# A change to a kernel

A Trainium2 kernel in raw Bass. Each change is traced through the code before it is run; then its result is given, and at the end why.

## The inputs

From the reference program:

~~~python
D_MODEL = 1024
BATCH = 1
SEQ = 1024
DEPTH = 1
MIX_WIDTH = D_MODEL // 2
HG_KEY_DIM = 128
HG_HEADS = MIX_WIDTH // HG_KEY_DIM
HG_VAL_DIM = MIX_WIDTH // HG_HEADS
HG_KEY_WIDTH = HG_HEADS * HG_KEY_DIM
HG_WIDTH = HG_HEADS * HG_VAL_DIM
HG_CHUNK = 64
DIFF_HEAD_DIM = 64
DIFF_HEADS = MIX_WIDTH // (2 * DIFF_HEAD_DIM)
DIFF_QK_WIDTH = DIFF_HEADS * 2 * DIFF_HEAD_DIM
DIFF_V_WIDTH = DIFF_HEADS * 2 * DIFF_HEAD_DIM
Q_BLOCK = 128
IN_WIDTH = 2 * HG_KEY_WIDTH + 2 * HG_WIDTH + 2 * DIFF_QK_WIDTH + 2 * DIFF_V_WIDTH + 2 * D_MODEL
RMS_EPS = 1e-6
kernel_name = "hybrid_hgrn2_diffattn_gated_block"
_drawn_inputs = setup_inputs
def setup_inputs(seed: int = 0) -> dict:
    key = jax.random.key(seed)
    ks = jax.random.split(key, 20)
    f32 = jnp.float32
    n = lambda k, shape, s: jax.random.normal(k, shape, f32) * s
    return {
        "x": n(ks[0], (BATCH, SEQ, D_MODEL), 1.0),
        "c": n(ks[1], (BATCH, D_MODEL), 1.0),
        "w_ada": n(ks[2], (DEPTH, D_MODEL, 3 * D_MODEL), D_MODEL ** -0.5),
        "b_ada": n(ks[3], (DEPTH, 3 * D_MODEL), 0.01),
        "g_pre": 1.0 + n(ks[4], (DEPTH, D_MODEL), 0.02),
        "g_post": 1.0 + n(ks[5], (DEPTH, D_MODEL), 0.02),
        "w_in": n(ks[6], (DEPTH, D_MODEL, IN_WIDTH), D_MODEL ** -0.5),
        "lb_logits": n(ks[7], (DEPTH + 1, HG_KEY_WIDTH), 0.5),
        "hg_norm_gain": 1.0 + n(ks[8], (DEPTH, HG_WIDTH), 0.02),
        "lambda_q1": n(ks[9], (DEPTH, DIFF_HEAD_DIM), 0.1),
        "lambda_k1": n(ks[10], (DEPTH, DIFF_HEAD_DIM), 0.1),
        "lambda_q2": n(ks[11], (DEPTH, DIFF_HEAD_DIM), 0.1),
        "lambda_k2": n(ks[12], (DEPTH, DIFF_HEAD_DIM), 0.1),
        "diff_norm_gain": 1.0 + n(ks[13], (DEPTH, DIFF_V_WIDTH), 0.02),
        "w_branch_a": n(ks[14], (DEPTH, HG_WIDTH, D_MODEL), HG_WIDTH ** -0.5),
        "w_branch_b": n(ks[15], (DEPTH, DIFF_V_WIDTH, D_MODEL), DIFF_V_WIDTH ** -0.5),
        "w_out": n(ks[16], (DEPTH, D_MODEL, D_MODEL), D_MODEL ** -0.5),
    }
def setup_inputs(seed=0):
    import zlib
    import numpy as np
    out = dict(_drawn_inputs(seed))
    spreads = {}
    factors = {'b_ada': 3.826,
     'g_pre': 3.243,
     'g_post': 13.595,
     'hg_norm_gain': 31.342,
     'lambda_q1': 27.691,
     'lambda_k1': 41.558,
     'lambda_k2': 37.352,
     'diff_norm_gain': 38.007,
     'lambda_q2': 8.0}
    for name, (base, spread) in spreads.items():
        noise = np.random.default_rng([zlib.crc32(name.encode()), seed]).standard_normal(out[name].shape)
        drawn = base * np.exp(spread * noise) if base else spread * noise
        out[name] = __import__('jax').numpy.asarray(drawn.astype(out[name].dtype))
    for name, factor in factors.items():
        out[name] = (out[name] * factor).astype(out[name].dtype)
    return out
~~~

## The kernel

This version passes the check below. Parts that the changes do not touch are left out, as marked.

~~~python
from contextlib import ExitStack
import numpy as np
import concourse.bass as bass
from concourse import mybir
ALU = mybir.AluOpType
ACT = mybir.ActivationFunctionType
AX_X = mybir.AxisListType.X
F32 = mybir.dt.float32
F32R = mybir.dt.float32r
I32 = mybir.dt.int32
P = 128
D = 1024
S = 1024
KT = D // P
NT = S // P
HALF = 512
HEADS = 4
MIX = 512
LEVELS = [1, 2, 4, 8, 16, 32, 64]
EPS = 1e-6
LAM_INIT = 0.8 - 0.6 * 1.0
NEG = -1e30
BIG = 2.0 ** 64
DOWN = 2.0 ** -8
UP = 2.0 ** 16
RS = 2.0 ** -12
OVER = P / (RS * 2.0 ** 128)
RS_HALF = 2.0 ** -6
HEAD_KINDS = ["f", "q", "i", "hg", "dq", "dk", "dv", "dg"]
BASE = {"q": 0, "f": 512, "i": 1024, "hg": 1536, "dq": 2048, "dk": 2560, "dv": 3072, "dg": 3584,
        "ma": 4096, "mb": 5120}
SLOTS = 2 * len(HEAD_KINDS)
ROUNDS = HEADS + 2
TILES = ROUNDS * SLOTS // 2
BY_DVE = {"hg", "dq", "dk", "dg"}
def kind_of(j):
    r, k = divmod(j, len(HEAD_KINDS))
    if r < HEADS:
        return HEAD_KINDS[k], BASE[HEAD_KINDS[k]] + P * r
    name = "ma" if r == HEADS else "mb"
    return name, BASE[name] + P * k
def dve_reads(g):
    return sum(kind_of(n // 2)[0] in BY_DVE for n in range(g))
def units(r, s, v):
    out = []
    a = r - 1
    att = 0 <= a < HEADS
    rec = r < HEADS
    if v == 0:
        if att and 2 <= s <= 9:
            out.append(("pv", a, s - 2))
        if att and s <= 7:
            out.append(("qk", a, s))
        if att and 1 <= s <= 8:
            out.append(("tr", a, 2 * (s - 1)))
        if rec:
            out += {8: [("lev", r, 4)], 9: [("lev", r, 6)], 10: [("lev", r, 8)], 11: [("vt", r, 1)], 12: [("kt", r, 1)],
                    13: [("st", r, 1)], 14: [("dvt", r, 0), ("o", r, 1)], 15: [("ssa", r, 1)]}.get(s, [])
        if att and s in (11, 12):
            out.append(("ssb", a, s - 11))
    else:
        if att and 5 <= s <= 8:
            out.append(("tr", a, 2 * (s - 1) + 1))
        if rec:
            out += {4: [("lev", r, 0)], 5: [("lev", r, 1)], 6: [("lev", r, 2)], 7: [("lev", r, 3)],
                    8: [("lev", r, 5)], 9: [("lev", r, 7)], 10: [("vt", r, 0)], 11: [("kt", r, 0)],
                    12: [("st", r, 0)], 13: [("o", r, 0)], 14: [("dvt", r, 1), ("ssa", r, 0)]}.get(s, [])
        if r >= HEADS and (r, s) != (HEADS, 0):
            out.append(("br", 0, SLOTS * (r - HEADS) + s - 1))
    return out
def all_units():
    out = [u for r in range(ROUNDS) for s in range(SLOTS) for v in range(2) for u in units(r, s, v)]
    return out + [("br", 0, 2 * SLOTS - 1)]
ORDER = all_units()
AT = {u: n for n, u in enumerate(ORDER)}
BANK_Y = {"ssa": "act", "pv": "act", "vt": "act", "kt": "act", "o": "act", "lev": "dve", "st": "dve", "br": "dve"}
BANK_X = {"tr": "act", "dvt": "act", "ssb": "act"}
O_SPLITS = {(HEADS - 1, 14): [(0, 0), (0, 2)], (HEADS - 1, 15): [(0, 1)], (HEADS, 0): [(0, 3), (0, 4)],
            (HEADS, 10): [(1, 0)], (HEADS, 11): [(1, 1)], (HEADS, 12): [(1, 2)], (HEADS, 13): [(1, 3)],
            (HEADS, 14): [(1, 4)]}
FINISH_A = [[(1, 3), (1, 4)]] * (HEADS - 1) + [[(0, 15), (1, 0)]]
FINISH_B = [(1, 13), (1, 14)]
ROOT_A = [[(1, 3), (1, 3)]] * (HEADS - 1) + [[(0, 15), (1, 0)]]
def at_end(r, s, plan):
    return [(h, n) for h in range(HEADS) for n in range(2)
            for dr, ds in [(plan[h] if isinstance(plan[0], list) else plan)[n]] if (h + dr, ds) == (r, s)]
def before(u, names):
    return sum(x[0] in names for x in ORDER[:AT[u]])
def y_act(u):
    return before(u, [k for k, e in BANK_Y.items() if e == "act"])
def y_dve(u):
    return before(u, [k for k, e in BANK_Y.items() if e == "dve"])
def x_act(u):
    return before(u, list(BANK_X))
def build(nc, x, c, w_ada, b_ada, g_pre, g_post, w_in, lb_logits, hg_norm_gain, lambda_q1, lambda_k1,
          lambda_q2, lambda_k2, diff_norm_gain, w_branch_a, w_branch_b, w_out, out):
    ctx = ExitStack()
    with ctx:
        BLOCK = 4096
        START = 16512
        def block_at(name, at, n=1, dt=F32, shape=None):
            return nc.alloc_sbuf_tensor_at(name, shape or [P, n * 1024], dt, offset=START + int(at * BLOCK))
# ... lines 103 to 116 left out
        st = block_at("st", 35)
# ... lines 118 to 120 left out
        Y_AT = [34, 36, 37, 39, 40, 41, 42, 43]
# ... lines 122 to 141 left out
        WO_AT = [38, 48, 49, 26, 27, 28, 29, 47]
# ... lines 143 to 146 left out
        def small(name, n, dt=F32):
            t = nc.alloc_sbuf_tensor_at(name, [P, n], dt, offset=small_at[0])
            small_at[0] += 4 * ((n + 7) // 8 * 8)
            return t
# ... lines 151 to 155 left out
        def col(n):
            used[0] += n
            return cols[:, used[0] - n:used[0]]
# ... lines 159 to 161 left out
        VECS = used[0]
# ... lines 163 to 168 left out
        f64_, f128_ = col(16), col(8)
        lam_sum, lam_exp, neg_lam = col(2), col(2), col(1)
        mx, nm, den, rden, c1 = col(2), col(4), col(4), col(2), col(1)
        ss_o, r_o, t_o = col(NT), col(NT), col(1)
# ... lines 173 to 176 left out
        lam_in = block_at("lam_in", 47, 1, F32, [P, 4, 64])
# ... lines 178 to 183 left out
        sig = f2
        pj = [ctx.enter_context(nc.psum_tensor(f"pj{n}", [P, HALF], F32)) for n in range(2)]
        sp = ctx.enter_context(nc.psum_tensor("sp", [P, 2, 1024], F32))
        bx = ctx.enter_context(nc.psum_tensor("bx", [P, HALF], F32))
        by = ctx.enter_context(nc.psum_tensor("by", [P, HALF], F32))
        def sem(name):
            return ctx.enter_context(nc.semaphore(name))
# ... lines 191 to 193 left out
        s_lam = sem("s_lam")
# ... lines 195 to 214 left out
        s_lamd = sem("s_lamd")
# ... lines 216 to 220 left out
        s_pa = sem("s_pa")
        s_pd = sem("s_pd")
        s_unit = {n: sem("s_u_" + n) for n in ("ssa", "pv", "tr", "ssb", "vt", "lev", "kt", "dvt", "st", "o", "br", "qk")}
        s_ya = sem("s_ya")
        s_yd = sem("s_yd")
# ... lines 226 to 236 left out
        s_oah = sem("s_oah")
# ... lines 238 to 263 left out
        s_ysum = sem("s_ysum")
# ... lines 265 to 270 left out
        def tr_count(tiles):
            h, i = divmod(tiles, NT)
            return 12 * h + i + max(0, i - 4)
        def rms_a(h):
            return stage if h < HEADS - 1 else k
        def h_part(n):
            half, kk = divmod(n, KT)
            return kk, slice(kk * S + half * HALF, kk * S + (half + 1) * HALF)
        def h_low(eng, n):
            _, ks = h_part(n)
            eng.wait_ge(s_htmp, n + 1)
            eng.wait_ge(s_hhi, n + 1)
            eng.tensor_tensor(h_lo[:, ks], h_tmp[n % 4][:, :], h_hi[:, ks].bitcast(F32), ALU.subtract).then_inc(s_h[n % 2], 1)
        @block.sync
        def _(sp_):
            def load_w(j):
                _, base = kind_of(j)
                if j >= 2:
                    sp_.wait_ge(s_wlo, j - 1)
                sp_.dma_start(w_raw[j % 2][:, :].rearrange("p (k n) -> p k n", k=KT),
                              w_in_v[:, :, base:base + P]).then_inc(s_w[j % 2], 16)
            def load_wb(m):
                b, mm = divmod(m, KT)
                if m:
                    sp_.wait_ge(s_wblo, m)
                else:
                    sp_.wait_ge(s_yd, y_dve(("st", HEADS - 1, 0)))
                src = (w_branch_a if b == 0 else w_branch_b)[0].rearrange("(k p) n -> p k n", p=P)
                sp_.dma_start(wb_raw[:, :].rearrange("p (k n) -> p k n", k=HEADS),
                              src[:, :, mm * P:(mm + 1) * P]).then_inc(s_wb, 16)
            for t in range(NT):
                sp_.dma_start(x_in[:, t * D:(t + 1) * D], x_v[t * P:(t + 1) * P, :]).then_inc(s_xl[t], 16)
                if t == 1:
                    row = 0
                    for v in (c, b_ada, g_pre, g_post, hg_norm_gain, diff_norm_gain, lb_logits):
                        rows = v.rearrange("a (k p) -> (a k) p", p=P)
                        sp_.dma_start(vec_rows[row:row + rows.shape[0], :], rows).then_inc(s_small, 16)
                        row += rows.shape[0]
            for kt_ in range(KT):
                if kt_ in (2, 3):
                    load_w(kt_ - 2)
                sp_.dma_start(ada[:, kt_ * 2 * D:(kt_ + 1) * 2 * D],
                              w_ada[0, kt_ * P:(kt_ + 1) * P, 0:2 * D]).then_inc(s_ada[kt_], 16)
            for j in range(TILES):
                if j >= 2:
                    load_w(j)
                if 2 <= j <= 4:
                    if j == 2:
                        for n in range(2):
                            sp_.wait_ge(s_h[n], KT)
                    for kt_ in range(3 * (j - 2), min(3 * (j - 1), KT)):
                        sp_.dma_start(ada_g[:, kt_ * D:(kt_ + 1) * D],
                                      w_ada[0, kt_ * P:(kt_ + 1) * P, 2 * D:3 * D]).then_inc(s_agl, 16)
                r, kk = divmod(j, 8)
                if j >= HEADS * 8:
# ... lines 326 to 348 left out
        def _(pool):
            def select(t, view, pattern, base, mult, fill, op=ALU.is_ge):
                pool.affine_select(out=view, in_=view, compare_op=op, fill=fill, base=base,
                                   pattern=pattern, channel_multiplier=mult).then_inc(s_const, 1)
                done[0] += 1
            done = [0]
            for t, v in [(ident, 0.0), (causal, 0.0), (ones, 1.0)] + [(m, 1.0) for m in masks]:
                pool.memset(t[:, :], v).then_inc(s_const, 1)
                done[0] += 1
            pool.wait_ge(s_const, done[0])
            select(ident, ident[:, :], [[-1, P]], 0, 1, 1.0, ALU.not_equal)
            select(causal, causal[:, :], [[-1, P]], 0, 1, NEG)
            for g, m in zip(LEVELS, masks):
                view = m[:, :].rearrange("p (b j) -> p b j", j=g)
                select(m, view, [[-2 * g, 64 // g], [0, g]], 0, 1, 0.0)
            pool.wait_ge(s_const, done[0])
            for g, m in zip(LEVELS, masks):
                view = m[:, :].rearrange("p (b j) -> p b j", j=g)
                select(m, view, [[2 * g, 64 // g], [0, g]], g - 1, -1, 0.0)
            for j in range(TILES):
                if j == 2:
                    for n in range(1, 2 * KT, 2):
                        h_low(pool, n)
                pool.wait_ge(s_w[j % 2], 16 * (j // 2 + 1))
                if j >= 2:
                    pool.wait_ge(s_proj, 2 * (j - 1))
                pool.tensor_copy(w_hi[j % 2][:, :], w_raw[j % 2][:, :]).then_inc(s_whi, 1)
                pool.wait_ge(s_whi, j + 1)
                pool.tensor_tensor(w_lo[j % 2][:, :], w_raw[j % 2][:, :], w_hi[j % 2][:, :].bitcast(F32),
                                   ALU.subtract).then_inc(s_wlo, 1)
        N_IDENT = 10 + 1
        N_CONST = 10 + 2 + 7 + 7
        @block.tensor
        def _(pe):
            def unit_start(u):
                if u[0] in BANK_X:
                    if x_act(u):
                        pe.wait_ge(s_xa, x_act(u))
                elif u[0] in BANK_Y:
                    if y_act(u):
                        pe.wait_ge(s_ya, y_act(u))
                    if y_dve(u):
                        pe.wait_ge(s_yd, y_dve(u))
            def unit(u):
# ... lines 393 to 463 left out
                elif name == "br":
# ... lines 465 to 468 left out
                    for h4 in range(HEADS):
# ... lines 470 to 473 left out
                        last = pe.matmul(by[:, :], wl, o_hi[b][:, os_], start=False, stop=(h4 == HEADS - 1))
                last.then_inc(s_unit[name], 1)
            pe.wait_ge(s_const, N_IDENT)
            pe.wait_ge(s_small, 7 * 16)
            pe.transpose(bx[:, 0:VECS], vec_rows[0:VECS, :], ident[0:VECS, 0:VECS]).then_inc(s_vect, 1)
            pe.wait_ge(s_const, N_CONST)
            for n in range(2 * KT):
                kk, half = n % KT, n // KT
                pe.wait_ge(s_xn, 4 * (half + 1))
                if n >= 4:
                    pe.wait_ge(s_xt, n - 3)
                if n == KT:
                    pe.wait_ge(s_acc, KT - 1)
                bank = sp[:, (n % 4) // 2, (n % 2) * HALF:(n % 2 + 1) * HALF]
                for t in range(4):
                    last = pe.transpose(bank[:, t * P:(t + 1) * P],
                                        x_in[:, (4 * half + t) * D + kk * P:(4 * half + t) * D + (kk + 1) * P], ident[:, :])
                last.then_inc(s_xtr, 1)
# ... lines 492 to 526 left out
                    last = pe.matmul(pj[g % 2][:, :], wl, h_hi[:, hs], start=False, stop=(kk == KT - 1))
                last.then_inc(s_proj, 1)
            unit(("br", 0, 2 * SLOTS - 1))
            for n in range(KT):
                bank = (bx, by)[n // 4]
                if n == 4:
                    pe.wait_ge(s_ysum, 2 * SLOTS)
                last = pe.matmul(bank[:, (n % 4) * P:(n % 4 + 1) * P], gate_col[:, n:n + 1].to_broadcast([P, P]),
                                 ident[:, :], start=True, stop=True)
            last.then_inc(s_gb, 1)
            for t in range(NT):
                if t >= 2:
                    pe.wait_ge(s_y2f, t - 1)
# ... lines 540 to 547 left out
                                             rhs[:, kk * D + n * HALF:kk * D + (n + 1) * HALF],
                                             start=(kk == 0 and lhs is yh and rhs is wo_hi),
                                             stop=(kk == KT - 1 and lhs is yl))
                last.then_inc(s_y2, 1)
        @block.scalar
        def _(act):
            for n, t in enumerate((lambda_q1, lambda_k1, lambda_q2, lambda_k2)):
                act.dma_start(lam_in[:, n, :], t.to_broadcast([P, 64])).then_inc(s_lam, 16)
            act.wait_ge(s_vec, 1)
            act.activation(c_sig, c_col, ACT.Sigmoid).then_inc(s_sigc, 1)
            act.wait_ge(s_lb, 1)
            act.activation(lb, lb_diff, ACT.Sigmoid).then_inc(s_sigc, 1)
            act.activation(one_less_lb, lb_diff, ACT.Sigmoid, scale=-1.0).then_inc(s_sigc, 1)
            for t in range(NT):
                act.wait_ge(s_xl[t], 16)
                if t:
                    act.wait_ge(s_ssx, t)
                act.activation(sq_x[:, :], x_in[:, t * D:(t + 1) * D], ACT.Square,
                               accum_out=ss_x[:, t:t + 1]).then_inc(s_ssx, 1)
            act.wait_ge(s_rx, 1)
            act.activation(r_x, r_x, ACT.Sqrt).then_inc(s_rsq, 1)
            act.wait_ge(s_rx, 2)
            for t in range(NT):
                act.activation(x_in[:, t * D:(t + 1) * D], x_in[:, t * D:(t + 1) * D], ACT.Copy,
                               scale=r_x[:, t:t + 1]).then_inc(s_xn, 1)
            for n in range(2 * KT):
                kk, half = n % KT, n // KT
                act.wait_ge(s_xtr, n + 1)
                act.activation(x_t[:, kk * S + half * HALF:kk * S + (half + 1) * HALF],
                               sp[:, (n % 4) // 2, (n % 2) * HALF:(n % 2 + 1) * HALF], ACT.Copy).then_inc(s_xt, 1)
            act.wait_ge(s_lamd, 1)
            act.activation(lam_exp, lam_sum, ACT.Exp).then_inc(s_lame, 1)
            act.wait_ge(s_mod, 1)
            act.wait_ge(s_xt, 2 * KT)
# ... lines 582 to 585 left out
            def evict(g):
                name, _ = kind_of(g // 2)
                r, s = divmod(g, SLOTS)
                src = pj[g % 2]
                ts = slice((g % 2) * HALF, (g % 2 + 1) * HALF)
                act.wait_ge(s_proj, g + 1)
                if name == "f":
                    if r:
                        act.wait_ge(s_unit["ssa"], 2 * r)
                    act.activation(f[:, ts], src[:, :], ACT.Sigmoid)
                    act.activation(k[:, ts], src[:, :], ACT.Sigmoid, scale=-1.0).then_inc(s_pa, 1)
                elif name == "q":
                    if r:
                        act.wait_ge(s_unit["o"], 2 * r)
                    act.activation(q[:, ts], src[:, :], ACT.Copy).then_inc(s_pa, 1)
                elif name == "i":
                    if r:
                        act.wait_ge(s_oah, 2 * r)
                    act.activation(stage[:, ts], src[:, :], ACT.Copy).then_inc(s_pa, 1)
                elif name == "dv":
                    act.wait_ge(s_unit["vt"], 2 * (r + 1))
                    act.activation(stage[:, ts], src[:, :], ACT.Copy).then_inc(s_pa, 1)
                elif name in ("hg", "dg"):
                    if r:
                        act.wait_ge(s_oah if name == "hg" else s_obh, 2 * r)
                    act.activation((gate_a if name == "hg" else gate_b)[:, ts], src[:, :], ACT.Sigmoid).then_inc(s_pa, 1)
                elif name == "dq":
                    if r:
                        act.wait_ge(s_unit["qk"], 16 * r)
                    else:
                        act.wait_ge(s_agd, KT)
                    for m in range(2):
                        last = act.activation(q_st[m][0:64, ts], src[64 * m:64 * m + 64, :], ACT.Copy)
                    last.then_inc(s_pa, 1)
                elif name == "dk":
                    for m in range(2):
                        act.activation(k_hh[m][0:64, ts], src[64 * m:64 * m + 64, :], ACT.Copy)
                        last = act.activation(k_hh[m][64:P, ts], src[64 * m:64 * m + 64, :], ACT.Copy)
                    last.then_inc(s_pa, 1)
                else:
                    n = g - SLOTS * HEADS
                    if n:
                        act.wait_ge(s_ysum, n)
                    else:
                        act.wait_ge(s_upd, 8 * HEADS)
                    act.activation(sig[:, :], src[:, :], ACT.Sigmoid).then_inc(s_pa, 1)
            def unit(u):
                name, h, n = u
                if name == "qk":
                    i, w = n, (n + 1) * P
                    for m in range(2):
                        no = NT * h + i
                        act.wait_ge(s_max, 2 * no + m + 1)
                        if m == 0 and no >= 2:
                            act.wait_ge(s_unit["tr"], tr_count(no - 1))
                        if m == 1 and i > 0:
                            act.wait_ge(s_comb, no)
                        if m == 1 and i == 0 and h > 0:
                            act.wait_ge(s_obh, 2 * h)
                        dst = p0[i % 2] if m == 0 else p1
                        act.activation(dst[:, 0:w], sp[:, m, 0:w], ACT.Exp, bias=nm[:, 2 * (i % 2) + m:2 * (i % 2) + m + 1],
                                       scale=0.125, accum_out=den[:, 2 * (i % 2) + m:2 * (i % 2) + m + 1]).then_inc(s_exp, 1)
                elif name == "tr":
                    i, half = divmod(n, 2)
                    w = min(4, i + 1 - 4 * half) * P
                    act.wait_ge(s_unit["tr"], before(u, ["tr"]) + 1)
                    if half == 0 and NT * h + i > 0:
                        act.wait_ge(s_unit["pv"], NT * h + i)
                    act.activation(at[:, half * HALF:half * HALF + w], bx[:, 0:w], ACT.Copy).then_inc(s_xa, 1)
                elif name == "pv":
                    act.wait_ge(s_unit["pv"], NT * h + n + 1)
                    act.activation(ob[:, h * S + n * P:h * S + (n + 1) * P], by[:, 0:P], ACT.Copy).then_inc(s_ya, 1)
                elif name == "vt":
                    act.wait_ge(s_unit["vt"], 2 * h + n + 1)
                    act.activation(v_tok[:, n * HALF:(n + 1) * HALF], by[:, :], ACT.Copy).then_inc(s_ya, 1)
                elif name == "dvt":
                    act.wait_ge(s_unit["dvt"], 2 * h + n + 1)
                    act.activation(va_tok[:, n * HALF:(n + 1) * HALF], bx[:, :], ACT.Copy).then_inc(s_xa, 1)
                elif name == "kt":
                    act.wait_ge(s_unit["kt"], 2 * h + n + 1)
                    act.activation(kt[:, n * HALF:(n + 1) * HALF], by[:, :], ACT.Copy).then_inc(s_ya, 1)
                elif name == "o":
                    act.wait_ge(s_unit["o"], 2 * h + n + 1)
                    act.activation(oa[:, h * S + n * HALF:h * S + (n + 1) * HALF], by[:, :], ACT.Copy).then_inc(s_ya, 1)
                    act.wait_ge(s_clipa, 2 * h + n + 1)
                    zs = slice(n * HALF, (n + 1) * HALF)
                    act.activation(k[:, zs], k[:, zs], ACT.Square, scale=DOWN).then_inc(s_sqa, 1)
                elif name == "ssa":
                    act.wait_ge(s_unit["ssa"], 2 * h + n + 1)
                    if h < HEADS - 1 and n == 0:
                        act.wait_ge(s_unit["dvt"], 2 * (h + 1))
                    act.activation(rms_a(h)[:, n * HALF:(n + 1) * HALF], by[:, :], ACT.Copy).then_inc(s_ya, 1)
                elif name == "ssb":
                    act.wait_ge(s_unit["ssb"], 2 * h + n + 1)
                    act.activation(p1[:, n * HALF:(n + 1) * HALF], bx[:, :], ACT.Copy).then_inc(s_xa, 1)
                elif name == "br" and n >= SLOTS and n % 2 == 1:
                    m = (n - SLOTS) // 2
                    act.wait_ge(s_ysum, n + 1)
                    act.activation(y_hi[m][:, :], y[m][:, :], ACT.Copy).then_inc(s_yhi, 1)
            def root(rv, rt, buf, h, n):
                act.wait_ge(rv, 2 * h + n + 1)
                zs = slice(n * HALF, (n + 1) * HALF)
                act.activation(buf[:, zs], buf[:, zs], ACT.Sqrt).then_inc(rt, 1)
            def wb_high(m):
                act.wait_ge(s_wb, 16 * (m + 1))
                if m:
                    act.wait_ge(s_unit["br"], 2 * m)
                act.activation(wb_hi[:, :], wb_raw[:, :], ACT.Copy).then_inc(s_wbhi, 1)
            def o_high(b, n):
                done = (s_oah, s_obh)[b]
                cut = slice(n * S, (n + 1) * S) if n < 3 else slice(3 * S + (n - 3) * HALF, 3 * S + (n - 2) * HALF)
                act.wait_ge(done, 2 * (n + 1) if n < 3 else 4 + n)
                if b == 0 and n in (0, 2):
                    act.wait_ge(s_unit["o"], 2 * HEADS)
                act.activation(o_hi[b][:, cut], (oa, ob)[b][:, cut], ACT.Copy).then_inc(s_ohi[b], 1)
            for g in range(ROUNDS * SLOTS):
                r, s = divmod(g, SLOTS)
                late = s in (1, 2)
                if g and not late:
                    evict(g - 1)
                if r >= HEADS and s % 2 == 1:
                    wb_high(KT * (r - HEADS) + s // 2)
                for u in sorted(units(r, s, 0), key=lambda u: u[0] == "qk"):
                    unit(u)
                if late:
                    evict(g - 1)
                for u in units(r, s, 1):
                    unit(u)
                for h, n in at_end(r, s, ROOT_A):
                    root(s_rva, s_rta, rms_a(h), h, n)
                for h, n in at_end(r, s, FINISH_B):
                    root(s_rvb, s_rtb, p1, h, n)
                for b, n in O_SPLITS.get((r, s), []):
                    o_high(b, n)
                if 1 <= r <= HEADS and s == 9:
# ... lines 721 to 740 left out
        def _(dve):
            seq = [0]
            def then(ins):
                seq[0] += 1
                ins.then_inc(s_dv, 1)
                dve.wait_ge(s_dv, seq[0])
            dve.wait_ge(s_vect, 1)
            dve.tensor_copy(vec_cols, bx[:, 0:VECS]).then_inc(s_vec, 1)
            dve.wait_ge(s_vec, 1)
            dve.tensor_tensor(lb_diff, lb_raw[:, 0:HEADS], lb_raw[:, HEADS:2 * HEADS], ALU.subtract).then_inc(s_lb, 1)
            dve.wait_ge(s_sigc, 1)
            then(dve.tensor_tensor(c_silu, c_col, c_sig, ALU.mult))
            dve.tensor_scalar(gain_a, gain_a, RS_HALF, None, ALU.mult)
            dve.tensor_scalar(gain_b, gain_b, (1.0 - LAM_INIT) * RS_HALF, None, ALU.mult).then_inc(s_gain, 1)
            dve.wait_ge(s_lam, 64)
            then(dve.tensor_tensor(lam_in[:, 0, :], lam_in[:, 0, :], lam_in[:, 1, :], ALU.mult))
            then(dve.tensor_tensor(lam_in[:, 2, :], lam_in[:, 2, :], lam_in[:, 3, :], ALU.mult))
            dve.reduce_sum(lam_sum[:, 0:1], lam_in[:, 0, :], AX_X)
            dve.reduce_sum(lam_sum[:, 1:2], lam_in[:, 2, :], AX_X).then_inc(s_lamd, 1)
            dve.wait_ge(s_ssx, NT)
            then(dve.tensor_scalar(ss_x, ss_x, RS / D, EPS * RS, ALU.mult, ALU.add))
            dve.reciprocal(r_x, ss_x).then_inc(s_rx, 1)
            dve.wait_ge(s_rsq, 1)
            dve.tensor_scalar(r_x, r_x, RS_HALF, None, ALU.mult).then_inc(s_rx, 1)
            for kk in range(KT):
# ... lines 766 to 769 left out
                    if kk == 0:
                        dve.tensor_scalar(acc[:, zs], row, c_silu[:, 0:1], None, ALU.mult).then_inc(s_acc, 1)
                    else:
                        dve.wait_ge(s_acc, kk)
                        dve.scalar_tensor_tensor(out=acc[:, zs], in0=row, scalar=c_silu[:, kk:kk + 1], in1=acc[:, zs],
                                                 op0=ALU.mult, op1=ALU.add).then_inc(s_acc, 1)
            dve.wait_ge(s_modp, 1)
            then(dve.tensor_tensor(mod_both, bx[:, 0:2 * KT], b_mod, ALU.add))
            dve.scalar_tensor_tensor(out=mod_s, in0=mod_1, scalar=1.0, in1=pre_col, op0=ALU.add,
                                     op1=ALU.mult).then_inc(s_mod, 1)
            dve.wait_ge(s_mod, 1)
            dve.wait_ge(s_xt, 2 * KT)
            for n in range(2 * KT):
# ... lines 783 to 795 left out
            def evict(g):
                name, _ = kind_of(g // 2)
                r, s = divmod(g, SLOTS)
                src = pj[g % 2]
                ts = slice((g % 2) * HALF, (g % 2 + 1) * HALF)
                if name == "f":
                    dve.wait_ge(s_pa, g + 1)
                    dve.tensor_scalar(f[:, ts], f[:, ts], one_less_lb[:, r:r + 1], lb[:, r:r + 1], ALU.mult, ALU.add)
                    dve.tensor_scalar(k[:, ts], k[:, ts], one_less_lb[:, r:r + 1], None, ALU.mult).then_inc(s_f, 1)
                elif name in ("hg", "dg"):
                    dve.wait_ge(s_pa, g + 1)
                    gate = gate_a if name == "hg" else gate_b
                    dve.tensor_tensor(gate[:, ts], gate[:, ts], src[:, :], ALU.mult).then_inc(s_pd, 1)
                elif name == "dq":
                    dve.wait_ge(s_pa, g + 1)
                    for m in range(2):
                        last = dve.tensor_tensor(q_st[m][64:P, ts], src[64 * m:64 * m + 64, :],
                                                 q_st[m][0:64, ts].bitcast(F32), ALU.subtract)
                    last.then_inc(s_pd, 1)
                elif name == "dk":
                    dve.wait_ge(s_pa, g + 1)
                    for m in range(2):
                        for half in range(2):
                            hp = slice(64 * half, 64 * half + 64)
                            last = dve.tensor_tensor(k_ll[m][hp, ts], src[64 * m:64 * m + 64, :],
                                                     k_hh[m][0:64, ts].bitcast(F32), ALU.subtract)
                    last.then_inc(s_pd, 1)
            fs = {1: f[:, :], 2: f2[:, :], 4: f[:, 0:256], 8: f[:, 256:384], 16: f[:, 384:448], 32: f[:, 448:480],
                  64: f64_, 128: f128_}
            def update(h, g):
                pairs = fs[g].rearrange("p (b s) -> p b s", s=2)
                qv = q[:, :].rearrange("p (b s j) -> p b s j", s=2, j=g)[:, :, 1, :]
                kv = k[:, :].rearrange("p (b s j) -> p b s j", s=2, j=g)[:, :, 0, :]
                shape = [P, 512 // g, g]
                dve.tensor_tensor(qv, qv, pairs[:, :, 0:1].to_broadcast(shape), ALU.mult)
                dve.tensor_tensor(kv, kv, pairs[:, :, 1:2].to_broadcast(shape), ALU.mult).then_inc(s_upd, 1)
            def products(g):
                pairs = fs[g].rearrange("p (b s) -> p b s", s=2)
                then(dve.tensor_tensor(fs[2 * g], pairs[:, :, 0], pairs[:, :, 1], ALU.mult))
            def unit(u):
# ... lines 836 to 845 left out
                elif name == "lev":
# ... lines 847 to 857 left out
                    else:
                        g = LEVELS[n - 2]
                        dve.wait_ge(s_upd, 8 * h + n - 1)
                        update(h, g)
                        dve.wait_ge(s_yd, y_dve(u))
                        dst = sc[:, :].rearrange("p (c b s j) -> p c b s j", c=NT, s=2, j=g)[:, :, :, 1, :]
                        mask = masks[n - 2][:, :].bitcast(I32).rearrange("p (a b j) -> p a b j", a=1, j=g)
                        src = by[:, :].rearrange("p (c b j) -> p c b j", c=NT, j=g)
                        dve.copy_predicated(dst, mask.to_broadcast([P, NT, 64 // g, g]), src).then_inc(s_yd, 1)
                        products(g)
                elif name == "st":
                    dve.wait_ge(s_unit["st"], 2 * h + n + 1)
                    if n == 0:
                        dve.wait_ge(s_upd, 8 * h + 8)
                    for cc in range(4 * n, min(4 * n + 4, NT - 1)):
                        dst, src = st[:, cc * P:(cc + 1) * P], by[:, (cc % 4) * P:(cc % 4 + 1) * P]
                        if cc == 0:
                            ins = dve.tensor_copy(dst, src)
                        else:
                            ins = dve.scalar_tensor_tensor(out=dst, in0=st[:, (cc - 1) * P:cc * P], scalar=f128_[:, cc:cc + 1],
                                                           in1=src, op0=ALU.mult, op1=ALU.add)
                        then(ins)
                    dve.tensor_copy(t_o, f128_[:, 0:1]).then_inc(s_yd, 1)
                elif name == "o":
                    dve.wait_ge(s_ya, y_act(u) + 1)
                    zs = slice(n * HALF, (n + 1) * HALF)
                    dve.tensor_scalar(k[:, zs], oa[:, h * S + n * HALF:h * S + (n + 1) * HALF], BIG, -BIG,
                                      ALU.min, ALU.max).then_inc(s_clipa, 1)
                elif name in ("ssa", "ssb"):
                    buf = rms_a(h) if name == "ssa" else p1
# ... lines 888 to 894 left out
                    dve.scalar_tensor_tensor(out=buf[:, zs], in0=buf[:, zs], scalar=OVER, in1=buf[:, zs], op0=ALU.is_gt,
                                             op1=ALU.mult).then_inc(s_rva if name == "ssa" else s_rvb, 1)
                elif name == "br":
                    m, half = divmod(n % SLOTS, 2)
                    dve.wait_ge(s_unit["br"], n + 1)
                    dve.wait_ge(s_pa, SLOTS * HEADS + n + 1)
                    ys = y[m][:, half * HALF:(half + 1) * HALF]
                    if n < SLOTS:
                        dve.tensor_tensor(ys, by[:, :], sig[:, :], ALU.mult).then_inc(s_yd, 1)
                        dve.wait_ge(s_yd, y_dve(u) + 1)
                        dve.tensor_copy(t_o, sig[:, 0:1]).then_inc(s_ysum, 1)
                    else:
                        dve.tensor_tensor(sig[:, :], by[:, :], sig[:, :], ALU.mult).then_inc(s_yd, 1)
                        dve.wait_ge(s_yd, y_dve(u) + 1)
                        dve.tensor_tensor(ys, ys, sig[:, :], ALU.add).then_inc(s_ysum, 1)
            def y_low(m):
                dve.wait_ge(s_yhi, m + 1)
                dve.tensor_tensor(y_lo[m][:, :], y[m][:, :], y_hi[m][:, :].bitcast(F32),
                                  ALU.subtract).then_inc(s_ylo, 1)
            def wb_low(m):
                dve.wait_ge(s_wbhi, m + 1)
                dve.tensor_tensor(wb_lo[:, :], wb_raw[:, :], wb_hi[:, :].bitcast(F32), ALU.subtract).then_inc(s_wblo, 1)
            def o_low(b, n):
                cut = slice(n * S, (n + 1) * S) if n < 3 else slice(3 * S + (n - 3) * HALF, 3 * S + (n - 2) * HALF)
                dve.wait_ge(s_ohi[b], n + 1)
                dve.tensor_tensor(o_lo[b][:, cut], (oa, ob)[b][:, cut], o_hi[b][:, cut].bitcast(F32),
                                  ALU.subtract).then_inc(s_olo[b], 1)
            def combine(h, i):
                w, pair = (i + 1) * P, 2 * (i % 2)
                dve.wait_ge(s_exp, 2 * (NT * h + i) + 2)
                then(dve.reciprocal(rden[:, 0:2], den[:, pair:pair + 2]))
                then(dve.tensor_tensor(c1, rden[:, 1:2], neg_lam, ALU.mult))
                then(dve.tensor_scalar(p1[:, 0:w], p1[:, 0:w], c1, None, ALU.mult))
                dve.scalar_tensor_tensor(out=p0[i % 2][:, 0:w], in0=p0[i % 2][:, 0:w], scalar=rden[:, 0:1], in1=p1[:, 0:w],
                                         op0=ALU.mult, op1=ALU.add).then_inc(s_comb, 1)
            def finish(rt, o, gain, gate, h, n, done):
                dve.wait_ge(rt, 2 * h + n + 1)
                buf = rms_a(h) if o is oa else p1
                zs = slice(n * HALF, (n + 1) * HALF)
                os_ = o[:, h * S + n * HALF:h * S + (n + 1) * HALF]
                then(dve.tensor_tensor(os_, os_, buf[:, zs], ALU.mult))
                dve.scalar_tensor_tensor(out=os_, in0=os_, scalar=gain[:, h:h + 1], in1=gate[:, zs],
                                         op0=ALU.mult, op1=ALU.mult).then_inc(done, 1)
            for g in range(ROUNDS * SLOTS):
                r, s = divmod(g, SLOTS)
                a = r - 1
                late = s in (1, 2)
                if g and not late:
                    evict(g - 1)
                if r >= HEADS and s % 2 == 1:
                    wb_low(KT * (r - HEADS) + s // 2)
                for u in units(r, s, 0):
                    if u[0] != "ssb":
                        unit(u)
                if late:
                    evict(g - 1)
                if r == 0 and 5 <= s <= 8:
                    if s == 5:
                        dve.wait_ge(s_agl, 16 * KT)
# ... lines 954 to 962 left out
                    dve.wait_ge(s_gps, 1)
                    then(dve.tensor_tensor(gate_col, bx[:, 0:KT], b_gate, ALU.add))
                    dve.tensor_tensor(gate_col, gate_col, post_col, ALU.mult).then_inc(s_gp, 1)
                if r == HEADS + 1 and s >= 3 and s % 2 == 1:
                    y_low((s - 3) // 2)
                for u in units(r, s, 1):
                    unit(u)
                if 1 <= r <= HEADS and s <= 7:
                    combine(a, s)
                if 1 <= r <= HEADS and s in (12, 13):
                    unit(("ssb", a, s - 12))
                for h, n in at_end(r, s, FINISH_A):
                    finish(s_rta, oa, gain_a, gate_a, h, n, s_oah)
                for h, n in at_end(r, s, FINISH_B):
                    finish(s_rtb, ob, gain_b, gate_b, h, n, s_obh)
                for b, n in O_SPLITS.get((r, s), []):
                    o_low(b, n)
                if 1 <= r <= HEADS and s == 9:
                    dve.wait_ge(s_ya, y_act(("pv", a, 7)) + 1)
                    for z in range(2):
                        dve.tensor_scalar(p1[:, z * HALF:(z + 1) * HALF], ob[:, a * S + z * HALF:a * S + (z + 1) * HALF],
                                          BIG, -BIG, ALU.min, ALU.max).then_inc(s_clipb, 1)
            unit(("br", 0, 2 * SLOTS - 1))
            y_low(KT - 1)
# ... lines 987 to 1005 left out
_INS = ["x", "c", "w_ada", "b_ada", "g_pre", "g_post", "w_in", "lb_logits", "hg_norm_gain", "lambda_q1", "lambda_k1",
        "lambda_q2", "lambda_k2", "diff_norm_gain", "w_branch_a", "w_branch_b", "w_out"]
def kernel(**inputs):
# ... lines 1009 to 1012 left out
    for name in _INS:
        a = np.ascontiguousarray(inputs[name])
        arrays[f"in_{name}"] = a
        args.append(nc.dram_tensor(f"in_{name}", a.shape, mybir.dt.from_np(a.dtype), kind="ExternalInput").ap())
    out = nc.dram_tensor("out_x", inputs["x"].shape, F32, kind="ExternalOutput").ap()
# ... lines 1018 to 1021 left out
~~~

## The check

Each version is built for the chip and then run in the instruction-level simulator with its race detector on. The run must end, and the outputs must be finite and agree with the reference within bounds. A version can fail by a data race, a semaphore race, a deadlock, NaN or inf, wrong values, a read of memory that it has not written, or a refusal by the build. The simulator fills memory that was never written with NaN and refuses most reads of bytes that still belong to an earlier tile. The race detector takes semaphore waits and drains, with what follows from them, as order. Queue order serves between TensorE's matmuls and transposes, except in the row-tile case below; on another engine it does not order a compute instruction's write after an earlier compute instruction's read, whatever the distance. It also counts as data races, when nothing orders them, two engines on one PSUM bank and 32-partition quadrant, reads included; two matmuls from different row tiles of one tiling mode into one bank and quadrant; and two Pool instructions in which different Q7 cores both read or both write the same 16 partitions, the cores being counted from each operand's start partition. A wait on an engine's compute instruction covers its earlier compute instructions. Most reads of SBUF or PSUM bytes last written under another tensor's name are refused, padding included.

## Change 1, to the kernel above

~~~diff
--- before.py
+++ after.py
@@ -41,6 +41,13 @@
     return name, BASE[name] + P * k
 def dve_reads(g):
     return sum(kind_of(n // 2)[0] in BY_DVE for n in range(g))
+def br_slot(n):
+    first = SLOTS * HEADS
+    if n < 10:
+        return first + n + 3
+    if n < SLOTS:
+        return first + {10: 13, 11: 13, 12: 14, 13: 15, 14: 16, 15: 16}[n]
+    return first + n + 1
 def units(r, s, v):
     out = []
     a = r - 1
@@ -65,8 +72,7 @@
             out += {4: [("lev", r, 0)], 5: [("lev", r, 1)], 6: [("lev", r, 2)], 7: [("lev", r, 3)],
                     8: [("lev", r, 5)], 9: [("lev", r, 7)], 10: [("vt", r, 0)], 11: [("kt", r, 0)],
                     12: [("st", r, 0)], 13: [("o", r, 0)], 14: [("dvt", r, 1), ("ssa", r, 0)]}.get(s, [])
-        if r >= HEADS and (r, s) != (HEADS, 0):
-            out.append(("br", 0, SLOTS * (r - HEADS) + s - 1))
+        out += [("br", 0, n) for n in range(2 * SLOTS) if br_slot(n) == SLOTS * r + s]
     return out
 def all_units():
     out = [u for r in range(ROUNDS) for s in range(SLOTS) for v in range(2) for u in units(r, s, v)]
@@ -75,12 +81,14 @@
 AT = {u: n for n, u in enumerate(ORDER)}
 BANK_Y = {"ssa": "act", "pv": "act", "vt": "act", "kt": "act", "o": "act", "lev": "dve", "st": "dve", "br": "dve"}
 BANK_X = {"tr": "act", "dvt": "act", "ssb": "act"}
-O_SPLITS = {(HEADS - 1, 14): [(0, 0), (0, 2)], (HEADS - 1, 15): [(0, 1)], (HEADS, 0): [(0, 3), (0, 4)],
-            (HEADS, 10): [(1, 0)], (HEADS, 11): [(1, 1)], (HEADS, 12): [(1, 2)], (HEADS, 13): [(1, 3)],
-            (HEADS, 14): [(1, 4)]}
-FINISH_A = [[(1, 3), (1, 4)]] * (HEADS - 1) + [[(0, 15), (1, 0)]]
-FINISH_B = [(1, 13), (1, 14)]
-ROOT_A = [[(1, 3), (1, 3)]] * (HEADS - 1) + [[(0, 15), (1, 0)]]
+O_SPLITS = {(HEADS - 1, 15): [(0, 0)], (HEADS, 0): [(0, 1)], (HEADS, 1): [(0, 2), (0, 3)], (HEADS, 2): [(0, 4)],
+            (HEADS, 10): [(1, 0)], (HEADS, 11): [(1, 1)], (HEADS, 12): [(1, 2)],
+            (HEADS, 14): [(1, 3), (1, 4)]}
+FINISH_A = [[(1, 3), (1, 4)]] * (HEADS - 1) + [[(1, 0), (1, 1)]]
+FINISH_B = [(1, 14), (1, 14)]
+ROOT_A = [[(1, 3), (1, 3)]] * (HEADS - 1) + [[(1, 0), (1, 1)]]
+def wb_at(g):
+    return [m for m in range(2 * KT) if br_slot(2 * m) == g + 1]
 def at_end(r, s, plan):
     return [(h, n) for h in range(HEADS) for n in range(2)
             for dr, ds in [(plan[h] if isinstance(plan[0], list) else plan)[n]] if (h + dr, ds) == (r, s)]
@@ -307,12 +315,12 @@
                         sp_.dma_start(vec_rows[row:row + rows.shape[0], :], rows).then_inc(s_small, 16)
                         row += rows.shape[0]
             for kt_ in range(KT):
-                if kt_ in (2, 3):
-                    load_w(kt_ - 2)
+                if kt_ == 3:
+                    load_w(0)
                 sp_.dma_start(ada[:, kt_ * 2 * D:(kt_ + 1) * 2 * D],
                               w_ada[0, kt_ * P:(kt_ + 1) * P, 0:2 * D]).then_inc(s_ada[kt_], 16)
             for j in range(TILES):
-                if j >= 2:
+                if j >= 1:
                     load_w(j)
                 if 2 <= j <= 4:
                     if j == 2:
@@ -482,7 +490,7 @@
                 pe.wait_ge(s_xn, 4 * (half + 1))
                 if n >= 4:
                     pe.wait_ge(s_xt, n - 3)
-                if n == KT:
+                if n == 12:
                     pe.wait_ge(s_acc, KT - 1)
                 bank = sp[:, (n % 4) // 2, (n % 2) * HALF:(n % 2 + 1) * HALF]
                 for t in range(4):
@@ -530,7 +538,7 @@
             for n in range(KT):
                 bank = (bx, by)[n // 4]
                 if n == 4:
-                    pe.wait_ge(s_ysum, 2 * SLOTS)
+                    pe.wait_ge(s_ysum, SLOTS)
                 last = pe.matmul(bank[:, (n % 4) * P:(n % 4 + 1) * P], gate_col[:, n:n + 1].to_broadcast([P, P]),
                                  ident[:, :], start=True, stop=True)
             last.then_inc(s_gb, 1)
@@ -551,8 +559,6 @@
                 last.then_inc(s_y2, 1)
         @block.scalar
         def _(act):
-            for n, t in enumerate((lambda_q1, lambda_k1, lambda_q2, lambda_k2)):
-                act.dma_start(lam_in[:, n, :], t.to_broadcast([P, 64])).then_inc(s_lam, 16)
             act.wait_ge(s_vec, 1)
             act.activation(c_sig, c_col, ACT.Sigmoid).then_inc(s_sigc, 1)
             act.wait_ge(s_lb, 1)
@@ -567,6 +573,8 @@
             act.wait_ge(s_rx, 1)
             act.activation(r_x, r_x, ACT.Sqrt).then_inc(s_rsq, 1)
             act.wait_ge(s_rx, 2)
+            for n, t in enumerate((lambda_q1, lambda_k1, lambda_q2, lambda_k2)):
+                act.dma_start(lam_in[:, n, :], t.to_broadcast([P, 64])).then_inc(s_lam, 16)
             for t in range(NT):
                 act.activation(x_in[:, t * D:(t + 1) * D], x_in[:, t * D:(t + 1) * D], ACT.Copy,
                                scale=r_x[:, t:t + 1]).then_inc(s_xn, 1)
@@ -624,11 +632,19 @@
                     last.then_inc(s_pa, 1)
                 else:
                     n = g - SLOTS * HEADS
-                    if n:
-                        act.wait_ge(s_ysum, n)
-                    else:
+                    m, half = divmod(n % SLOTS, 2)
+                    if n == 0:
+                        act.wait_ge(s_unit["o"], 2 * HEADS)
+                    elif n == 2:
+                        act.wait_ge(s_oah, 2 * HEADS)
+                    elif n == 6:
+                        act.wait_ge(s_unit["qk"], 16 * HEADS)
+                    elif n == SLOTS:
                         act.wait_ge(s_upd, 8 * HEADS)
-                    act.activation(sig[:, :], src[:, :], ACT.Sigmoid).then_inc(s_pa, 1)
+                    elif n > SLOTS:
+                        act.wait_ge(s_ysum, n - SLOTS)
+                    dst = sig if n >= SLOTS else y[m][:, half * HALF:(half + 1) * HALF]
+                    act.activation(dst[:, :], src[:, :], ACT.Sigmoid).then_inc(s_pa, 1)
             def unit(u):
                 name, h, n = u
                 if name == "qk":
@@ -680,7 +696,7 @@
                     act.activation(p1[:, n * HALF:(n + 1) * HALF], bx[:, :], ACT.Copy).then_inc(s_xa, 1)
                 elif name == "br" and n >= SLOTS and n % 2 == 1:
                     m = (n - SLOTS) // 2
-                    act.wait_ge(s_ysum, n + 1)
+                    act.wait_ge(s_ysum, n - SLOTS + 1)
                     act.activation(y_hi[m][:, :], y[m][:, :], ACT.Copy).then_inc(s_yhi, 1)
             def root(rv, rt, buf, h, n):
                 act.wait_ge(rv, 2 * h + n + 1)
@@ -703,14 +719,14 @@
                 late = s in (1, 2)
                 if g and not late:
                     evict(g - 1)
-                if r >= HEADS and s % 2 == 1:
-                    wb_high(KT * (r - HEADS) + s // 2)
                 for u in sorted(units(r, s, 0), key=lambda u: u[0] == "qk"):
                     unit(u)
                 if late:
                     evict(g - 1)
                 for u in units(r, s, 1):
                     unit(u)
+                for m in wb_at(g):
+                    wb_high(m)
                 for h, n in at_end(r, s, ROOT_A):
                     root(s_rva, s_rta, rms_a(h), h, n)
                 for h, n in at_end(r, s, FINISH_B):
@@ -752,11 +768,6 @@
             then(dve.tensor_tensor(c_silu, c_col, c_sig, ALU.mult))
             dve.tensor_scalar(gain_a, gain_a, RS_HALF, None, ALU.mult)
             dve.tensor_scalar(gain_b, gain_b, (1.0 - LAM_INIT) * RS_HALF, None, ALU.mult).then_inc(s_gain, 1)
-            dve.wait_ge(s_lam, 64)
-            then(dve.tensor_tensor(lam_in[:, 0, :], lam_in[:, 0, :], lam_in[:, 1, :], ALU.mult))
-            then(dve.tensor_tensor(lam_in[:, 2, :], lam_in[:, 2, :], lam_in[:, 3, :], ALU.mult))
-            dve.reduce_sum(lam_sum[:, 0:1], lam_in[:, 0, :], AX_X)
-            dve.reduce_sum(lam_sum[:, 1:2], lam_in[:, 2, :], AX_X).then_inc(s_lamd, 1)
             dve.wait_ge(s_ssx, NT)
             then(dve.tensor_scalar(ss_x, ss_x, RS / D, EPS * RS, ALU.mult, ALU.add))
             dve.reciprocal(r_x, ss_x).then_inc(s_rx, 1)
@@ -773,6 +784,11 @@
                         dve.wait_ge(s_acc, kk)
                         dve.scalar_tensor_tensor(out=acc[:, zs], in0=row, scalar=c_silu[:, kk:kk + 1], in1=acc[:, zs],
                                                  op0=ALU.mult, op1=ALU.add).then_inc(s_acc, 1)
+            dve.wait_ge(s_lam, 64)
+            then(dve.tensor_tensor(lam_in[:, 0, :], lam_in[:, 0, :], lam_in[:, 1, :], ALU.mult))
+            then(dve.tensor_tensor(lam_in[:, 2, :], lam_in[:, 2, :], lam_in[:, 3, :], ALU.mult))
+            dve.reduce_sum(lam_sum[:, 0:1], lam_in[:, 0, :], AX_X)
+            dve.reduce_sum(lam_sum[:, 1:2], lam_in[:, 2, :], AX_X).then_inc(s_lamd, 1)
             dve.wait_ge(s_modp, 1)
             then(dve.tensor_tensor(mod_both, bx[:, 0:2 * KT], b_mod, ALU.add))
             dve.scalar_tensor_tensor(out=mod_s, in0=mod_1, scalar=1.0, in1=pre_col, op0=ALU.add,
@@ -869,6 +885,8 @@
                     dve.wait_ge(s_unit["st"], 2 * h + n + 1)
                     if n == 0:
                         dve.wait_ge(s_upd, 8 * h + 8)
+                    else:
+                        dve.wait_ge(s_yd, y_dve(("st", h, 0)) + 1)
                     for cc in range(4 * n, min(4 * n + 4, NT - 1)):
                         dst, src = st[:, cc * P:(cc + 1) * P], by[:, (cc % 4) * P:(cc % 4 + 1) * P]
                         if cc == 0:
@@ -876,8 +894,10 @@
                         else:
                             ins = dve.scalar_tensor_tensor(out=dst, in0=st[:, (cc - 1) * P:cc * P], scalar=f128_[:, cc:cc + 1],
                                                            in1=src, op0=ALU.mult, op1=ALU.add)
-                        then(ins)
-                    dve.tensor_copy(t_o, f128_[:, 0:1]).then_inc(s_yd, 1)
+                        if cc == min(4 * n + 3, NT - 2):
+                            ins.then_inc(s_yd, 1)
+                        else:
+                            then(ins)
                 elif name == "o":
                     dve.wait_ge(s_ya, y_act(u) + 1)
                     zs = slice(n * HALF, (n + 1) * HALF)
@@ -900,9 +920,7 @@
                     dve.wait_ge(s_pa, SLOTS * HEADS + n + 1)
                     ys = y[m][:, half * HALF:(half + 1) * HALF]
                     if n < SLOTS:
-                        dve.tensor_tensor(ys, by[:, :], sig[:, :], ALU.mult).then_inc(s_yd, 1)
-                        dve.wait_ge(s_yd, y_dve(u) + 1)
-                        dve.tensor_copy(t_o, sig[:, 0:1]).then_inc(s_ysum, 1)
+                        dve.tensor_tensor(ys, by[:, :], ys, ALU.mult).then_inc(s_yd, 1)
                     else:
                         dve.tensor_tensor(sig[:, :], by[:, :], sig[:, :], ALU.mult).then_inc(s_yd, 1)
                         dve.wait_ge(s_yd, y_dve(u) + 1)
@@ -941,10 +959,8 @@
                 late = s in (1, 2)
                 if g and not late:
                     evict(g - 1)
-                if r >= HEADS and s % 2 == 1:
-                    wb_low(KT * (r - HEADS) + s // 2)
                 for u in units(r, s, 0):
-                    if u[0] != "ssb":
+                    if u[0] not in ("ssa", "ssb"):
                         unit(u)
                 if late:
                     evict(g - 1)
@@ -966,11 +982,18 @@
                 if r == HEADS + 1 and s >= 3 and s % 2 == 1:
                     y_low((s - 3) // 2)
                 for u in units(r, s, 1):
-                    unit(u)
+                    if u[0] != "ssa":
+                        unit(u)
+                for m in wb_at(g):
+                    wb_low(m)
                 if 1 <= r <= HEADS and s <= 7:
                     combine(a, s)
-                if 1 <= r <= HEADS and s in (12, 13):
-                    unit(("ssb", a, s - 12))
+                if 1 <= r <= HEADS and s in (13, 14):
+                    unit(("ssb", a, s - 13))
+                if r < HEADS and s == 15:
+                    unit(("ssa", r, 0))
+                if 1 <= r <= HEADS and s == 0:
+                    unit(("ssa", a, 1))
                 for h, n in at_end(r, s, FINISH_A):
                     finish(s_rta, oa, gain_a, gate_a, h, n, s_oah)
                 for h, n in at_end(r, s, FINISH_B):
~~~

### Trace

1. The diff, in order.
- `br_slot(n)` and `units`: the placement of the "br" units, which use bank `by`, `wb_hi`/`wb_lo` and `s_yd`.
- `O_SPLITS`, `FINISH_A`, `FINISH_B`, `ROOT_A`, `wb_at`: the slots of the o_hi/o_lo splits, norm roots, finishes and branch-weight splits.
- Sync: `load_w(0)` moves to kt_ 3 and `load_w(1)` to j=1.
- PE: the `s_acc` wait moves from n=8 to n=12. The tail waits for `s_ysum` at SLOTS.
- ACT: the lambda DMAs into `lam_in` move after `s_rx` 2. The sigmoid for ma goes straight into `y[m]`, with waits on `o`, `s_oah` and `qk`. `y_hi` waits for n-SLOTS+1, and `wb_high` moves.
- DVE: the lambda work moves after the `acc` loop. The last `st` write carries `s_yd`, with a new wait for n=1. For n<16, `br` multiplies `ys` in place. `wb_low`, `ssa` and `ssb` move.

2. `br_slot`, with first=64. Units n=0..9 go to slots 67..76, n=10 and 11 to 77, 12 to 78, 13 to 79, 14 and 15 to 80, and 16 to 81. Unit 30 goes to 95. Unit 31 goes to 96, which is outside the loop and is appended once in `all_units`; DVE and PE both call it at the tail. Each unit appears once and in rising order, so the `n + 1` counts of `s_unit["br"]` keep their meaning. The y_act/y_dve counts are recomputed from ORDER.

3. Is the sigmoid there before the multiply? Projection 64+n is evicted in slot 65+n. Unit 11 needs the eviction of slot 76 and runs in slot 77. Unit 15 needs slot 80, where `evict(g - 1)` precedes units of v=1. Unit 16 runs in slot 81, which is late, but that eviction also precedes `units(r, s, 1)`. DVE waits `s_pa >= SLOTS * HEADS + n + 1` in each case. This closes.

4. Branch weights. `wb_at` gives m=0 at g=66, m=1 at 68, m=5 at 76, m=6 at 77, m=7 at 79, m=8 at 80 and m=15 at 94. `wb_high(m)` waits for br 2m. For m=6 that is 12, reached by units 10 and 11 in slot 77, and the call follows them. For m=8 it is 16, reached in slot 80 by units 14 and 15. `wb_low(m)` waits for `s_wbhi` m+1. Unit 2m itself comes in slot g+1, so no cycle forms. `load_wb(8)` needs `s_wblo` 8, which is `wb_low(7)` in slot 79. The call of `load_wb` is left out.

5. Does `s_ysum` still count correctly? Only n>=16 increments it, 16 in all. Eviction n=17 waits for 1, which unit 16 gives in slot 81, and only then is `sig` overwritten. `y_hi[0]` waits for 2 at n=17. `y_hi[7]` waits for 16 at n=31, after the tail unit. The PE tail waits for 16, which follows the last read of `by`. The printed users agree. The left-out sync and PE lines cannot be checked for another user.

6. In-place `ys`. ACT writes it, DVE waits `s_pa`, then multiplies and increments `s_yd`. The later `tensor_tensor(ys, ys, sig, add)` waits `s_yd` at y_dve(u)+1, which covers that earlier write. The operands are one PSUM and one SBUF tensor, fp32, which is legal on VectorE. `dst[:, :]` on the 512-column AP `y[m][:, ...]` keeps the same 512 columns as `src`.

7. What did the blocks under `y` hold? `Y_AT` is 34, 36, 37, 39..43; most names at those blocks are left out. n=0 waits for all 8 "o" products, n=2 for `s_oah` 8, which covers the last finish reading `k` and `gate_a`, and n=6 for `s_unit["qk"]` 64. The pattern fits `v_tok` at 34, head buffers at 36 and 37, and the qk operands at 39..43, but the allocation cannot be confirmed. `st` at 35 is not in the list.

8. Can the qk wait hang? Eviction n=6 opens ACT slot 71, and the last qk unit is PE slot 71. That unit needs banks `sp` freed by the exps of slot 70 and combines up to tile 5 or 6. Its neighbour pv needs the `at` copies of slot 70 and `by` freed by unit 3, whose sigmoid was evicted in slot 68. Projection 71 needs `pj[1]` freed in slot 70. Nothing printed needs ACT slot 71, so the wait resolves. For n=2, `s_oah` 8 comes from DVE slot 65 while ACT waits in slot 67.

9. Norm chain for a. `ssa(3,0)` runs on DVE in slot 63 and `ssa(3,1)` in slot 64. Roots run in slots 64 and 65, and finishes in 64 and 65 after the ssa call. `s_rva` counts 7 and 8 match `2*h+n+1`. For h<3, `ssa(h,1)` is in slot 0 of the next round, the roots and first finish in slot 3 and the second in slot 4. The `i` eviction, which reuses `stage`, comes in slot 5 with its `s_oah` wait. `f` eviction overwrites `k`, which holds ssa results only for h=3.

10. Splits for a: (0,0) in slot 63, (0,1) in 64, (0,2) and (0,3) in 65, and (0,4) in 66. Their `s_oah` thresholds are 2, 4, 6, 7 and 8; 7 comes in slot 64 and 8 in slot 65. The pieces are now in n order, so `s_ohi` n+1 names the right piece. All are done before br 0 in slot 67.

11. Norm chain for b. PE and ACT ssb run in slots 11 and 12, DVE in 13 and 14, with both roots and finishes in 14. Splits (1,3) and (1,4) wait for `s_obh` 7 and 8. ACT issues both roots before the splits and DVE issues ssb before the finishes, so there is no cycle. The `dg` eviction in slot 15 waits for `s_obh` 2r, which slot 14 completes.

12. `st`. n=0 covers cc 0..3 and the increment sits at min(3,6)=3. n=1 covers 4..6 and it sits at min(7,6)=6. Each gives one `s_yd`, as the copy did. cc=4 reads the column written at cc=3. The Trainium skill warns that the VectorE DRAIN does not make a same-engine read after write safe. The added wait y_dve(("st",h,0))+1 supplies the order. PE's next `by` unit waits for both through `unit_start`, and the increment is on the last write itself.

13. Start-up. `load_w(0)` and `load_w(1)` still each occur once, before `load_w(2)`. The PE wait at 12 instead of 8: does the old one guard `x_t` over `ada`? Transposes 0..7 already write a half of every `x_t` block with no such wait, so units 8..11 touch no new block, and it looks like pacing. The value 7 is reached without PE.

14. Lambda. DVE waits for `s_lam` 64 of four DMAs, the full count. ACT reaches the DMAs after `s_rx` 2, which DVE gives before its `acc` loop. ACT waits for `s_lamd` only after its `x_t` copies; PE reaches those through `s_acc` 7, given before the lambda wait. No cycle forms. The later `then` on `mod_both` orders the reads before later DVE work. `lam_in` is at block 47, whose other start-up tenants are left out; a clash with `acc` cannot be excluded.

15. Weighing. No printed line yields a fault. The remaining doubts are the hidden placements at block 47 and at `Y_AT`, and hidden waits on `s_ysum`. The riskiest new access is ACT's sigmoid into `y[3]` at n=6. It is closed by `act.wait_ge(s_unit["qk"], 16 * HEADS)`, if the placement is as step 7 reads it. The forecast is a pass.

Verdict before the run: it passes the check (chance of passing: 75 in 100).

### Result

The version passed the check.

## Why change 1 passed

A near version deadlocked:

~~~text
DeadlockException: Deadlock detected!
simulate(): machine quiescent with 14 timeline(s) still parked — deadlock:
  Core 0: DVE waits for ACT, ACT waits for DVE.
  Core 0: DVE is stuck at I-8316 (TensorTensor, kernel.py:938): s_ohib (Sem182) is 3 and must be >= 4. ACT I-6703 (Activation, kernel.py:716) would add 1, but ACT is stuck at it; 1 more instruction would add to it.
  Core 0: ACT is stuck at I-6703 (Activation, kernel.py:716): s_obh (Sem177) is 6 and must be >= 7. DVE I-8329 (TensorScalarPtr, kernel.py:954) would add 1, but comes 7
~~~

From that version to this one:

~~~diff
--- before.py
+++ after.py
@@ -83,6 +83,6 @@
 BANK_X = {"tr": "act", "dvt": "act", "ssb": "act"}
 O_SPLITS = {(HEADS - 1, 15): [(0, 0)], (HEADS, 0): [(0, 1)], (HEADS, 1): [(0, 2), (0, 3)], (HEADS, 2): [(0, 4)],
-            (HEADS, 10): [(1, 0)], (HEADS, 11): [(1, 1)], (HEADS, 12): [(1, 2)], (HEADS, 13): [(1, 3)],
-            (HEADS, 14): [(1, 4)]}
+            (HEADS, 10): [(1, 0)], (HEADS, 11): [(1, 1)], (HEADS, 12): [(1, 2)],
+            (HEADS, 14): [(1, 3), (1, 4)]}
 FINISH_A = [[(1, 3), (1, 4)]] * (HEADS - 1) + [[(1, 0), (1, 1)]]
 FINISH_B = [(1, 14), (1, 14)]
~~~

The tightest spot is the end of attention head 3. `FINISH_B = [(1, 14), (1, 14)]` moves its first finish from slot 13 to slot 14 of round 4. `o_high(1, 3)` waits for `s_obh` to reach 4 + 3 = 7. Heads 0 to 2 give 6, so the seventh increment is that finish.

The passing `O_SPLITS` puts `(1, 3), (1, 4)` at `(HEADS, 14)`. In that slot ACT issues both roots before `o_high`, and DVE issues `ssb` and both finishes before `o_low`, so 7 and 8 both arrive.

The near version kept `(HEADS, 13): [(1, 3)]`. ACT then parks at I-6703 with `s_obh` at 6, needing 7, ahead of its slot 14 roots. DVE parks at I-8316, the `o_low` for piece 3, with `s_ohib` at 3, needing 4. The increment that ACT needs, I-8329, likely the `scalar_tensor_tensor` in `finish`, stands behind it on DVE. The two versions differ only in the slot of piece `(1, 3)`, which moves from the `(HEADS, 13)` entry to the `(HEADS, 14)` entry.

The deciding rule comes from the code and the message: each engine runs its stream in order, so a wait must not stand ahead of the instructions that lead to its own increment.

On a chip. No chip run of this version is shown, and a pass in the simulator leaves that open.

The trace in hindsight. The forecast was right. Step 11 decided it: it puts both finishes in slot 14, gives the thresholds 7 and 8, and checks roots before splits on ACT and `ssb` before finishes on DVE. Step 15 ranked the write into `y[3]` first, but the near run failed in step 11's place.

Step 13 is false in "The value 7 is reached without PE": DVE first waits for `s_vect` 1, which PE's opening transpose of `vec_rows` gives. That transpose precedes the `s_acc` wait, so no cycle follows.

Steps 4, 5, 7, 13 and 14 leaned on left-out lines. The pass settles, for the simulator, the doubts on `Y_AT`, block 47, the `s_acc` wait at n=12 and other users of `s_ysum`.

To carry over. When a slot table moves a producer to a later slot, recompute every threshold wait on its semaphore in the tables beside it. Check that, on both engines, the producing steps are issued before the waits that need them.
